# A change to a kernel

A Trainium2 kernel in Tile. Each change is traced through the code before it is run; then its result is given, and at the end why.

## The inputs

From the reference program:

~~~python
D_MODEL = 1024
BATCH = 1
SEQ = 1024
DEPTH = 2
N_META = 16
HEAD_DIM = 64
A_Q_HEADS = D_MODEL // HEAD_DIM
A_KV_HEADS = A_Q_HEADS // 4
IDX_HEADS = 8
IDX_DIM = 64
B_HEADS = D_MODEL // HEAD_DIM
D_FF = 4 * D_MODEL
BLOCK = 128
TOPK_MAX = 256
ROPE_THETA = 10000.0
EPS = 1e-6
N_A = DEPTH // 2
N_B = DEPTH - N_A
A_Q_W = A_Q_HEADS * HEAD_DIM
A_KV_W = A_KV_HEADS * HEAD_DIM
IDX_Q_W = IDX_HEADS * IDX_DIM
A_SPLITS = (A_Q_W, A_Q_W + A_KV_W, A_Q_W + 2 * A_KV_W,
            A_Q_W + 2 * A_KV_W + IDX_Q_W, A_Q_W + 2 * A_KV_W + IDX_Q_W + IDX_DIM)
A_IN_W = A_SPLITS[-1] + IDX_HEADS
B_W = B_HEADS * HEAD_DIM
KV_IN_W = 2 * B_W + B_HEADS
kernel_name = "yoco_dsa_fox_hybrid"
_drawn_inputs = setup_inputs
def setup_inputs(seed: int = 0) -> dict:
    key = jax.random.key(seed)
    ks = jax.random.split(key, 18)
    def dense(k, shape, fan_in, scale=1.0):
        return jax.random.normal(k, shape, jnp.float32) * (scale * fan_in ** -0.5)
    def gain(k, shape):
        return 1.0 + 0.02 * jax.random.normal(k, shape, jnp.float32)
    kv_kv = dense(ks[11], (D_MODEL, 2 * B_W), D_MODEL)
    kv_f = dense(ks[17], (D_MODEL, B_HEADS), D_MODEL, 0.25)
    return {
        "x": jax.random.normal(ks[0], (BATCH, SEQ, D_MODEL), jnp.float32),
        "meta_tokens": jax.random.normal(ks[1], (N_META, D_MODEL), jnp.float32),
        "attn_norm": gain(ks[2], (DEPTH, D_MODEL)),
        "mlp_norm": gain(ks[3], (DEPTH, D_MODEL)),
        "mlp_w1": dense(ks[4], (DEPTH, D_MODEL, D_FF), D_MODEL),
        "mlp_w2": dense(ks[5], (DEPTH, D_FF, D_MODEL), D_FF),
        "a_w_in": dense(ks[6], (N_A, D_MODEL, A_IN_W), D_MODEL),
        "a_q_gain": gain(ks[7], (N_A, HEAD_DIM)),
        "a_k_gain": gain(ks[8], (N_A, HEAD_DIM)),
        "a_w_out": dense(ks[9], (N_A, A_Q_W, D_MODEL), A_Q_W),
        "kv_norm": gain(ks[10], (D_MODEL,)),
        "kv_w": jnp.concatenate([kv_kv, kv_f], axis=1),
        "kv_f_bias": jax.random.uniform(ks[12], (B_HEADS,), jnp.float32, 1.0, 4.0),
        "kv_k_gain": gain(ks[13], (HEAD_DIM,)),
        "b_w_q": dense(ks[14], (N_B, D_MODEL, B_W), D_MODEL),
        "b_q_gain": gain(ks[15], (N_B, HEAD_DIM)),
        "b_w_out": dense(ks[16], (N_B, B_W, D_MODEL), B_W),
    }
def setup_inputs(seed=0):
    import zlib
    import numpy as np
    out = dict(_drawn_inputs(seed))
    spreads = {}
    factors = {'attn_norm': 3.578,
     'a_q_gain': 8.0,
     'a_k_gain': 8.0,
     'kv_norm': 8.0,
     'kv_k_gain': 8.0,
     'b_q_gain': 8.0}
    for name, (base, spread) in spreads.items():
        noise = np.random.default_rng([zlib.crc32(name.encode()), seed]).standard_normal(out[name].shape)
        drawn = base * np.exp(spread * noise) if base else spread * noise
        out[name] = __import__('jax').numpy.asarray(drawn.astype(out[name].dtype))
    for name, factor in factors.items():
        out[name] = (out[name] * factor).astype(out[name].dtype)
    return out
~~~

## The kernel

This version passes the check below. Parts that the changes do not touch are left out, as marked.

~~~python
import math
from contextlib import ExitStack
from itertools import islice
import concourse.bass as bass
import concourse.tile as tile
from concourse import mybir
from concourse.masks import make_identity
from concourse._compat import with_exitstack
F32 = mybir.dt.float32
F32R = mybir.dt.float32r
I32 = mybir.dt.int32
AF = mybir.ActivationFunctionType
OP = mybir.AluOpType
PSUM = bass.MemoryType.PSUM
P = 128
D = 1024
NK = D // P
SEQ = 1024
NMETA = 16
T = SEQ + NMETA
NB = SEQ // P
NW = NB + 1
HD = 64
AH = 16
AG = 4
IH = 8
FF = 4096
TOPK = 256
EPS = 1e-6
NEG = -1.0e30
FAR = -3.0e38
BIG = 2.0 ** 100
QW, KW = 1024, 256
CH_A = ((0, 348), (348, 346), (694, 346))
CH_Q = ((NMETA, 342), (NMETA + 342, 342), (NMETA + 684, 340))
CH_B = ((NMETA, 512), (NMETA + 512, 512))
CH_V = ((0, NMETA + 256), (NMETA + 256, 256), (NMETA + 512, 256), (NMETA + 768, 256))
SQW = 348
LOOKB = 2
PACE = 1.0
LAGB = (6, 3)
FILLS = (5, 10, 7, 8)
BPB = (2, 2, 1, 1, 2, 2, 1, 1)
L = [NMETA + P * (b + 1) for b in range(NB)]
SC_OFF = {}
_o = 0
for _b in range(1, NB):
    SC_OFF[_b] = _o
    _o += L[_b]
SC_W = _o
WIN = [(0, NMETA)] + [(NMETA + P * b, P) for b in range(NB)]
ACT_SET = (2, 3, 5, 6)
LAG = 2
def chunks_of(n):
    parts = -(-n // 512)
    size = -(-n // parts)
    size += size % 2
    out, s = [], 0
    while s < n:
        out.append((s, min(size, n - s)))
        s += size
    return out
@with_exitstack
def trunk(ctx: ExitStack, tc: tile.TileContext, x, meta_tokens, attn_norm, mlp_norm, mlp_w1, mlp_w2,
# ... lines 65 to 70 left out
    cst = ctx.enter_context(tc.tile_pool(name="cst", bufs=1))
    ps = ctx.enter_context(tc.tile_pool(name="ps", bufs=1, space=PSUM))
    wp = ctx.enter_context(tc.tile_pool(name="wp", bufs=2))
    big = ctx.enter_context(tc.tile_pool(name="big", bufs=1))
    n_ps = [0]
    def bank(tag="ps"):
        n_ps[0] += 1
        return ps.tile([P, 512], F32, tag=tag, name=f"ps{n_ps[0]}", bufs={"ps": 4, "pt": 3, "po": 1}[tag])
    nc.scalar.preload_act_table_set("natural_log_exp_and_others")
    ident = cst.tile([P, P], F32, name="ident")
    make_identity(nc, ident)
    sel = cst.tile([P, P], F32, name="sel")
# ... lines 83 to 85 left out
    sel2 = cst.tile([P, 2], F32, name="sel2")
# ... lines 87 to 89 left out
    ones = cst.tile([P, P], F32, name="ones")
    nc.vector.memset(ones, 1.0 / D)
    eps = cst.tile([P, 1], F32, name="eps")
    nc.vector.memset(eps, EPS)
    gains = cst.tile([P, 6], F32, name="gains")
    for i, g in enumerate((a_q_gain[0], a_k_gain[0], kv_k_gain, b_q_gain[0])):
        for half in range(2):
            nc.sync.dma_start(gains[HD * half:HD * half + HD, i:i + 1], g.rearrange("(p o) -> p o", o=1))
    G_AQ, G_AK, G_BK, G_BQ = (gains[:, i:i + 1] for i in range(4))
    ng = cst.tile([P, 4, NK], F32, name="ng")
    for i, g in enumerate((mlp_norm[0], mlp_norm[1], kv_norm, attn_norm[1])):
        nc.sync.dma_start(ng[:, i, :], g.rearrange("(k p) -> p k", p=P), allow_slow_non_contiguous=True)
    def copy(dst, src, scale=1.0):
        nc.scalar.activation(dst, src, AF.Copy, scale=scale)
    def f32(ap):
        return ap.bitcast(F32)
    def split(hi, lo, src, pool=False):
        copy(hi, src)
        (nc.gpsimd if pool else nc.vector).tensor_tensor(lo, src, f32(hi), OP.subtract)
    n_w = [0]
    def w_tiles():
        n_w[0] += 1
        i = n_w[0]
        return (wp.tile([P, NK, P], F32, tag="wr", name=f"wr{i}"), wp.tile([P, NK, P], F32R, tag="wh", name=f"wh{i}"),
                wp.tile([P, NK, P], F32R, tag="wl", name=f"wl{i}"))
    def weights(w, c0, n, r0=0, gain=None, pool=False):
        raw, wh, wl = w_tiles()
        nc.sync.dma_start(raw[:, :, 0:n], w[r0:r0 + D, c0:c0 + n].rearrange("(k p) m -> p k m", p=P))
        if gain is not None:
            nc.gpsimd.tensor_tensor(raw[:, :, 0:n], raw[:, :, 0:n],
                                    gain.rearrange("p (k o) -> p k o", o=1).to_broadcast([P, NK, n]), OP.mult)
        split(wh[:, :, 0:n], wl[:, :, 0:n], raw[:, :, 0:n], pool)
        return wh, wl
    def wide_weights(w, c0, gain=None):
        out_ = []
        for half in range(2):
            raw, wh, wl = (t.rearrange("p k m -> p (k m)").rearrange("p (k m) -> p k m", k=NK // 2) for t in w_tiles())
            nc.sync.dma_start(raw, w[half * 512:half * 512 + 512, c0:c0 + 256].rearrange("(k p) m -> p k m", p=P))
            if gain is not None:
                g = gain[:, 4 * half:4 * half + 4]
                nc.gpsimd.tensor_tensor(raw, raw, g.rearrange("p (k o) -> p k o", o=1).to_broadcast([P, NK // 2, 256]),
                                        OP.mult)
            split(wh, wl, raw)
            out_.append((wh, wl))
        return out_
    def gemm(w, c0, n, xh, xl, chunks, evac, r0=0, gain=None, pool=False):
        wh, wl = weights(w, c0, n, r0, gain, pool)
        outs = [bank("pt" if n_w[0] % 2 else "ps") for _ in chunks]
        for k in range(NK):
            for j, (a, b) in enumerate(((wh, xh), (wh, xl), (wl, xh))):
                for o, (s, m) in zip(outs, chunks):
                    nc.tensor.matmul(o[0:n, 0:m], a[:, k, 0:n], b[:, k, s:s + m],
                                     start=(k == 0 and j == 0), stop=(k == NK - 1 and j == 2))
            if k == NK - 1:
                evac([(o, s, m) for o, (s, m) in zip(outs, chunks)])
            yield
    def gemm_c(w, c0, n, xh, xl, chunks, evac, gain=None, pool=False, fine=False):
        wh, wl = weights(w, c0, n, 0, gain, pool)
        post = None
        for s, m in chunks:
            o = bank()
            for k in range(NK):
                for j, (a, b) in enumerate(((wh, xh), (wh, xl), (wl, xh))):
                    nc.tensor.matmul(o[0:n, 0:m], a[:, k, 0:n], b[:, k, s:s + m],
                                     start=(k == 0 and j == 0), stop=(k == NK - 1 and j == 2))
                if fine and k in (2, 5):
                    if post is not None:
                        post()
                        post = None
                    yield
            if post is not None:
                post()
            post = evac(o, s, m)
            yield
        if post is not None:
            post()
    def gemm_v(w, c0, xh, xl, evac, gain=None):
        ws = wide_weights(w, c0, gain)
        for t, (t0, n) in enumerate(WIN):
            o = bank()
            for half, (wh, wl) in enumerate(ws):
                for k in range(NK // 2):
                    for j, (a, b) in enumerate(((xh, wh), (xl, wh), (xh, wl))):
                        nc.tensor.matmul(o[:, 0:256], a[:, 4 * half + k, t0:t0 + P], b[:, k, :],
                                         start=(half == 0 and k == 0 and j == 0),
                                         stop=(half == 1 and k == NK // 2 - 1 and j == 2))
            evac(t, n, o)
            yield
    def weave(*gs):
        live = [[g[0], g[1], 0, g[2] if len(g) > 2 else 1.0] for g in gs]
        while live:
            x = min(live, key=lambda q: (q[2] + 0.5) / q[1] * q[3])
            if next(x[0], "end") == "end":
                live.remove(x)
            x[2] += 1
    def run(g):
        for _ in g:
            pass
    def pump(g, n):
        for _ in range(n):
            if next(g, "end") == "end":
                return False
        return True
    def chain(*gs):
        for g in gs:
            yield from g
    def alternate(a, b):
        live = True
        while live:
            live = False
            for g in (a, b):
                if next(g, "end") != "end":
                    live = True
                    yield
    def merge(a, na, b, nb):
        live = True
        while live:
            live = pump(a, na) | pump(b, nb)
    def newton(y, v, y2):
        nc.vector.scalar_tensor_tensor(y2, v, -0.5 * EPS, y2, OP.add, OP.mult)
        nc.vector.scalar_tensor_tensor(y, y2, 1.5, y, OP.add, OP.mult)
    def rsqrt_small(v, y, y2):
        nc.scalar.activation(y2, v, AF.Ln)
        nc.scalar.activation(y, y2, AF.Exp, scale=-0.5)
        nc.vector.tensor_tensor(y2, y, y, OP.mult)
        nc.vector.tensor_tensor(y2, y2, v, OP.mult)
        nc.vector.tensor_scalar(y2, y2, -0.5, 1.5, OP.mult, OP.add)
        nc.vector.tensor_tensor(y, y, y2, OP.mult)
    n_hn = [0]
    HW_ = 348
    def head_norm(hp, o, s, m, gain, dst, sqt, nb, ee=None):
        n_hn[0] += 1
        i = n_hn[0]
        src = o[:, 0:m]
        sq = sqt[:, 0:m]
        nc.scalar.activation(sq, src, AF.Square)
        return lambda: head_norm_rest(hp, i, src, sq, s, m, gain, dst, nb, ee)
    def head_norm_rest(hp, i, src, sq, s, m, gain, dst, nb, ee):
# ... lines 228 to 230 left out
        ln = hp.tile([P, HW_], F32, tag="ln", name=f"ln{i}", bufs=1)[:, 0:m]
        y = hp.tile([P, HW_], F32, tag="y", name=f"y{i}", bufs=1)[:, 0:m]
# ... lines 233 to 247 left out
    FULL = [P, NK, T]
    s3 = big.tile([P, IH, T], F32R, tag="A", name="qis")
    scb = big.tile(FULL, F32, tag="B", name="sc")
    sc = scb.rearrange("p k t -> p (k t)")
    spare = sc[:, SC_W:]
    eqb, rank = spare[:, 0:T], spare[:, T:2 * T]
# ... lines 254 to 257 left out
    def scs(b):
        return sc[:, SC_OFF[b]:SC_OFF[b] + L[b]]
    att_in = tc.alloc_tile_pool(name="att_in", bufs=1, reuse_waits="tile")
    tri = att_in.tile([P, P], F32, name="tri")
# ... lines 262 to 264 left out
    va = att_in.tile([P, NW, AG, P], F32R, name="va")
    ka = att_in.tile([P, AG // 2, T], F32, name="ka")
    s8 = att_in.tile([P, 3, NW * AH], F32, name="s8")
    xp = tc.alloc_tile_pool(name="xp", bufs=1)
    xh = xp.tile(FULL, F32R, name="xh")
    xl = xp.tile(FULL, F32R, name="xl")
    def x_rows(t):
        return meta_tokens if t == 0 else x[P * (t - 1):P * t, :]
    with tc.tile_pool(name="p0", bufs=6) as p0:
        gB = p0.tile([P, D], F32, name="gB", bufs=1)
        for t, (t0, n) in enumerate(WIN):
            xt = p0.tile([P, D], F32, tag="xt", name=f"xt{t}")
# ... lines 277 to 279 left out
            sq = p0.tile([P, D], F32, tag="xsq", name=f"xsq{t}", bufs=1)
            st = p0.tile([P, 4], F32, tag="st", name=f"st{t}")
# ... lines 282 to 289 left out
            for c in range(2):
                pt = bank().rearrange("p (j q) -> p j q", j=4)
                for j in range(4):
                    k = 4 * c + j
                    nc.tensor.transpose(pt[:, j, 0:n], xt[0:n, k * P:(k + 1) * P], ident[0:n, 0:n])
                split(xh[:, 4 * c:4 * c + 4, t0:t0 + n], xl[:, 4 * c:4 * c + 4, t0:t0 + n], pt[:, :, 0:n])
    w_in = a_w_in[0]
    with tc.tile_pool(name="inw", bufs=2, reuse_waits="tile") as iw:
        rc = iw.tile([P, T], F32, name="rc", bufs=1)
        rs = iw.tile([P, T], F32, name="rs", bufs=1)
        nc.sync.dma_start(rc, rope_cos)
        nc.sync.dma_start(rs, rope_sin)
        def rope(src, dst, rows, name):
            rot = iw.tile([P, T], F32, tag="rot", name=f"rot{name}", bufs=1)
            for q in range(0, rows, 32):
                o = q ^ 32
                nc.sync.dma_start(rot[q:q + 32], src[o:o + 32])
            nc.gpsimd.tensor_tensor(rot[0:rows], rot[0:rows], rs[0:rows], OP.mult)
            nc.gpsimd.tensor_tensor(src[0:rows], src[0:rows], rc[0:rows], OP.mult)
            nc.vector.tensor_tensor(dst, src[0:rows], rot[0:rows], OP.add)
        trifar = iw.tile([P, P], F32, name="trifar", bufs=1)
# ... lines 311 to 313 left out
        kih = iw.tile([P, T], F32R, name="kih", bufs=1)
        kil = iw.tile([P, T], F32R, name="kil", bufs=1)
        wsg = iw.tile([P, NB, IH], F32, name="wsg", bufs=1)
        wab = iw.tile([P, NB, IH], F32, name="wab", bufs=1)
        raws = {}
        def raw_tile(name, s):
            if s == 0:
                raws[name] = iw.tile([P, T], F32, tag="raw", name=f"raw_{name}")
            return raws[name]
        def ends(s):
            return s == CH_A[-1][0]
        def ki_evac(o, s, m):
# ... lines 326 to 330 left out
            rope(raw, raw[0:HD], HD, "ki")
            split(kih[0:HD], kil[0:HD], raw[0:HD])
            nc.sync.dma_start(f32(kih[HD:P]), f32(kih[0:HD]))
            nc.sync.dma_start(f32(kil[HD:P]), f32(kil[0:HD]))
            wt = bank()
            for b in range(1, NB):
                t0 = NMETA + P * b
                nc.tensor.transpose(wt[:, b * IH:b * IH + IH], wi[:, t0:t0 + P], ident[0:IH, 0:IH])
            wv = wt[:, IH:NB * IH].rearrange("p (b h) -> p b h", h=IH)
            nc.vector.tensor_scalar(wsg[:, 1:], wv, 0.0, 2.0, OP.is_ge, OP.mult)
            nc.vector.tensor_scalar(wsg[:, 1:], wsg[:, 1:], -1.0, None, OP.add)
            nc.vector.scalar_tensor_tensor(wab[:, 1:], wv, IH ** -0.5 * HD ** -0.5, wsg[:, 1:], OP.mult, OP.mult)
        def qi_evac(mi):
            def evac(o, s, m):
                raw = raw_tile(f"qi{mi}", s)
                copy(raw[:, s:s + m], o[:, 0:m])
                if not ends(s):
                    return
                rope(raw, raw, P, f"qi{mi}")
                e, o = 2 * mi, 2 * mi + 1
                copy(s3[0:HD, e], raw[0:HD])
                copy(s3[HD:P, o], raw[HD:P])
                nc.vector.tensor_tensor(s3[HD:P, e], raw[0:HD], f32(s3[0:HD, e]), OP.subtract)
                nc.vector.tensor_tensor(s3[0:HD, o], raw[HD:P], f32(s3[HD:P, o]), OP.subtract)
            return evac
        def k_evac(mi):
            def evac(o, s, m):
                raw = raw_tile(f"k{mi}", s)
                rest = head_norm(iw, o, s, m, G_AK, raw, sqa[:, s:], 1)
                def post():
                    rest()
                    if ends(s):
                        rope(raw, ka[:, mi], P, f"k{mi}")
                return post
            return evac
        def v_evac(t, n, o):
            split(va[0:n, t, :, 0:HD], va[0:n, t, :, HD:P], o[0:n, 0:KW].rearrange("p (g d) -> p g d", d=HD))
        rqb, qas = [], []
        def q_evac(mi):
            def evac(o, s, m):
                raw = raw_tile(f"q{mi}", s)
                nc.scalar.activation(sqa[:, s:s + m], o[:, 0:m], AF.Square)
                copy(raw[:, s:s + m], o[:, 0:m], G_AQ)
                if not ends(s):
                    return
                for t, (t0, n) in enumerate(WIN):
                    nc.tensor.matmul(rqb[0][:, t * AH + 2 * mi:t * AH + 2 * mi + 2], sqa[:, t0:t0 + P], sel2,
                                     start=True, stop=True)
                if mi == 0:
                    qas.append(big.tile(FULL, F32, tag="A", name="qa"))
                rope(raw, qas[0][:, mi], P, f"q{mi}")
            return evac
        def scores(b):
            sb = scs(b)
            t0 = NMETA + P * b
            for h in range(IH):
                for s, m in chunks_of(L[b]):
                    o = bank()
                    nc.tensor.matmul(o[:, 0:m], s3[:, h, t0:t0 + P], kih[:, s:s + m], start=True, stop=False)
                    nc.tensor.matmul(o[:, 0:m], s3[:, h, t0:t0 + P], kil[:, s:s + m], start=False, stop=True)
                    tm = iw.tile([P, 456], F32, tag="tm", name=f"tm{b}_{h}_{s}", bufs=2)
                    nc.scalar.activation(tm[:, 0:m], o[:, 0:m], AF.Relu, scale=wab[:, b, h:h + 1])
                    if h == 0:
                        nc.vector.tensor_scalar(sb[:, s:s + m], tm[:, 0:m], wsg[:, b, h:h + 1], None, OP.mult)
                    else:
                        nc.vector.scalar_tensor_tensor(sb[:, s:s + m], tm[:, 0:m], wsg[:, b, h:h + 1],
                                                       sb[:, s:s + m], OP.mult, OP.add)
                if h % 2:
                    yield
            nc.vector.tensor_tensor(sb[:, L[b] - P:], sb[:, L[b] - P:], trifar, OP.add)
        cand = iw.tile([P, 2, NB], I32, name="cand", bufs=1)
        flip = iw.tile([P, NB], I32, name="flip", bufs=1)
        cnt = iw.tile([P, 2, NB], F32, name="cnt", bufs=1)
        dlt = iw.tile([P, NB], I32, name="dlt", bufs=1)
        one = iw.tile([P, NB], I32, name="one", bufs=1)
        lim = iw.tile([P, NB], F32, name="lim", bufs=1)
        for b in range(1, NB):
            nc.vector.memset(lim[:, b:b + 1], float(L[b] - 2 * TOPK + 1 if b in ACT_SET else L[b] - TOPK))
        def count(b, dst, th, op):
            nc.vector.tensor_scalar(eqb[:, 0:L[b]], scs(b), th, None, op, OP.add, accum_out=dst[:, b:b + 1])
        def threshold(b0, b1):
            bs = slice(b0, b1)
            on_act = [b for b in range(b0, b1) if b in ACT_SET]
            on_dve = [b for b in range(b0, b1) if b not in ACT_SET]
            for b in range(b0, b1):
                count(b, cnt[:, 0], 0.0, OP.is_ge)
            nc.vector.tensor_scalar(dlt[:, bs], cnt[:, 0, bs], float(TOPK), -1.0, OP.is_lt, OP.mult)
            nc.vector.tensor_scalar(cand[:, 0, bs], dlt[:, bs], 1 << 30, None, OP.bitwise_xor)
            nc.vector.tensor_scalar(one[:, bs], dlt[:, bs], 2.0, 1.0, OP.mult, OP.add)
            yield
            cur = 0
            for bit in range(30, -1, -1):
                nxt = (1 << (bit - 1)) if bit else 0
                cf = cand[:, cur].bitcast(F32)
                for b in on_act:
                    nc.scalar.activation(ajunk[:, 0:L[b]], scs(b), AF.Sign, bias=cf[:, b:b + 1], scale=-1.0,
                                         accum_out=cnt[:, cur, b:b + 1])
                nc.vector.tensor_scalar(flip[:, bs], cand[:, cur, bs], nxt, None, OP.bitwise_xor)
                for b in on_dve:
                    count(b, cnt[:, cur], cf[:, b:b + 1], OP.is_lt)
                nc.vector.tensor_tensor(dlt[:, bs], cnt[:, cur, bs], lim[:, bs], OP.is_gt)
                nc.vector.scalar_tensor_tensor(cand[:, 1 - cur, bs], dlt[:, bs], bit, flip[:, bs],
                                               OP.logical_shift_left, OP.bitwise_xor)
                cur = 1 - cur
                yield
            up = cand[:, 1 - cur]
            nc.vector.tensor_tensor(up[:, bs], cand[:, cur, bs], one[:, bs], OP.add)
            for b in range(b0, b1):
                count(b, cnt[:, 0], up.bitcast(F32)[:, b:b + 1], OP.is_ge)
            nc.vector.tensor_scalar(dlt[:, bs], cnt[:, 0, bs], float(TOPK), None, OP.is_ge)
            nc.vector.tensor_tensor(one[:, bs], one[:, bs], dlt[:, bs], OP.mult)
            nc.vector.tensor_tensor(cand[:, cur, bs], cand[:, cur, bs], one[:, bs], OP.add)
            th = cand[:, cur].bitcast(F32)
            yield
            for b in range(b0, b1):
                mask(b, th)
                yield
        def mask(b, th):
            sb = scs(b)
            n = L[b]
            t = th[:, b:b + 1]
            count(b, cnt[:, 0], t, OP.is_gt)
            nc.vector.tensor_scalar(eqb[:, 0:n], sb, t, None, OP.is_equal)
            nc.vector.tensor_tensor_scan(rank[:, 0:n], eqb[:, 0:n], eqb[:, 0:n], 0.0, OP.add, OP.max)
            nc.vector.tensor_scalar(cnt[:, 1, b:b + 1], cnt[:, 0, b:b + 1], -1.0, float(TOPK), OP.mult, OP.add)
            nc.vector.scalar_tensor_tensor(eqb[:, 0:n], rank[:, 0:n], cnt[:, 1, b:b + 1], eqb[:, 0:n],
                                           OP.is_le, OP.mult)
            nc.vector.scalar_tensor_tensor(rank[:, 0:n], sb, t, eqb[:, 0:n], OP.is_gt, OP.add)
            nc.gpsimd.tensor_scalar(sb, rank[:, 0:n], -NEG, NEG, OP.mult, OP.add)
            nc.gpsimd.tensor_tensor(sb[:, n - P:], sb[:, n - P:], tri, OP.add)
        def a_gemm(c0, n, evac):
            return gemm_c(w_in, c0, n, xh, xl, CH_A, evac, pool=True)
        run(a_gemm(QW + 2 * KW + 512, HD + IH, ki_evac))
        for mi in range(IH // 2):
            run(a_gemm(QW + 2 * KW + mi * P, P, qi_evac(mi)))
        run(chain(*[a_gemm(QW + mi * P, P, k_evac(mi)) for mi in range(2)]))
        weave((chain(*[scores(b) for b in range(1, 5)]), 16), (gemm_v(w_in, QW + KW, xh, xl, v_evac), 9))
        rqb.append(bank())
        thr = threshold(1, 5)
        weave((chain(*[scores(b) for b in range(5, NB)]), 12),
              (chain(*[a_gemm(mi * P, P, q_evac(mi)) for mi in range(2)]), 6), (thr, 37))
        if "sc" in dbg:
            nc.sync.dma_start(dbg["sc"], sc[:, 0:SC_W])
        weave((threshold(5, NB), 36), (chain(*[a_gemm(mi * P, P, q_evac(mi)) for mi in range(2, QW // P)]), 18))
        qa = qas[0]
        rv, ry, ry2 = (s8[:, i] for i in range(3))
        nc.vector.tensor_scalar(rv, rqb[0][:, 0:NW * AH], EPS, None, OP.add)
        rsqrt_small(rv, ry, ry2)
        nc.vector.tensor_scalar(rv, ry, HD ** -0.5, None, OP.mult)
        nc.vector.tensor_scalar(ry2, ry, -(HD ** -0.5), None, OP.mult)
        sp8, sn8 = rv, ry2
        nc.vector.memset(bias0[:, 0:NMETA], 0.0)
        nc.vector.tensor_copy(bias0[:, NMETA:L[0]], tri)
    xp.release()
    if "qa" in dbg:
        nc.sync.dma_start(dbg["qa"], qa)
        nc.sync.dma_start(dbg["ka"], ka)
        nc.sync.dma_start(dbg["bias"], sc[:, 0:SC_W])
    with tc.tile_pool(name="atw", bufs=2, reuse_waits="tile") as aw:
        ks = aw.tile([P, AG, 2, T], F32R, name="ks", bufs=1)
        for g in range(AG):
            p0_, p1_ = HD * (g % 2), HD * (g % 2) + HD
            o0, o1 = HD - p0_, P - p0_
            split(ks[p0_:p1_, g, 0], ks[p0_:p1_, g, 1], ka[p0_:p1_, g // 2])
            nc.sync.dma_start(f32(ks[o0:o1, g]), f32(ks[p0_:p1_, g]))
        def q_stack(t0, name):
            qs = aw.tile([P, AH, P], F32R, tag="qs", name=f"qs{name}")
            qb = qa[:, :, t0:t0 + P]
            copy(qs[0:HD, 0::2], qb[0:HD])
            copy(qs[HD:P, 1::2], qb[HD:P])
            nc.gpsimd.tensor_tensor(qs[HD:P, 0::2], qb[0:HD], f32(qs[0:HD, 0::2]), OP.subtract)
            nc.gpsimd.tensor_tensor(qs[0:HD, 1::2], qb[HD:P], f32(qs[HD:P, 1::2]), OP.subtract)
            return qs
        def pv_out(po, g, t0, n, name):
            pov = po[:, 0:4 * n].rearrange("p (i e q) -> p i e q", i=2, e=2)
            for c0, e in ((0, 0), (HD, 1)):
                dst = qa[c0:c0 + HD, 2 * g:2 * g + 2, t0:t0 + n]
                copy(dst, pov[HD - c0:P - c0, :, e])
                nc.vector.tensor_tensor(dst, dst, pov[c0:c0 + HD, :, e], OP.add)
        def meta_block():
            qs = q_stack(0, "m")
            o = bank()
            M = NMETA
            for h in range(AH):
                for v in range(2):
                    nc.tensor.matmul(o[:, h * M:h * M + M], qs[:, h, :], ks[:, h // 4, v, 0:M],
                                     start=(v == 0), stop=(v == 1))
            pm = aw.tile([M, AH * M + P], F32, name="pm", bufs=1)
            nc.vector.memset(pm, 0.0)
            p3 = pm[:, 0:AH * M].rearrange("p (h s) -> p h s", s=M)
            o3 = o[0:M, 0:AH * M].rearrange("p (h s) -> p h s", s=M)
            st = aw.tile([M, 2, AH], F32, name="stm", bufs=1)
            tb = tri[0:M, 0:M].rearrange("p (o s) -> p o s", o=1).to_broadcast([M, AH, M])
            def bc(a):
                return a.rearrange("p (h o) -> p h o", o=1).to_broadcast([M, AH, M])
            nc.vector.tensor_tensor(p3, o3, bc(sp8[0:M, 0:AH]), OP.mult)
            nc.vector.tensor_tensor(p3, p3, tb, OP.add)
            nc.vector.reduce_max(st[:, 0], p3, axis=mybir.AxisListType.X)
            nc.vector.tensor_tensor(p3, p3, bc(st[:, 0]), OP.subtract)
            nc.scalar.activation(p3, p3, AF.Exp)
            nc.vector.reduce_sum(st[:, 1], p3, axis=mybir.AxisListType.X)
            nc.vector.reciprocal(st[:, 1], st[:, 1])
            nc.vector.tensor_tensor(p3, p3, bc(st[:, 1]), OP.mult)
            pt = bank()
            for h in range(AH):
                nc.tensor.transpose(pt[:, h * M:h * M + M], pm[:, h * M:h * M + P], ident[0:M, 0:M])
            th = aw.tile([M, 2, AH * M], F32R, name="thm", bufs=1)
            split(th[:, 0], th[:, 1], pt[0:M, 0:AH * M])
            for g in range(AG):
                po = bank()
                for v in range(2):
                    nc.tensor.matmul(po[:, 0:4 * M], va[0:M, 0, g, :], th[:, v, 4 * g * M:4 * g * M + 4 * M],
                                     start=(v == 0), stop=(v == 1))
                pv_out(po, g, 0, M, f"m{g}")
        pbuf = [aw.tile([P, T], F32, name=f"pb{i}", bufs=1) for i in range(8)]
        pbuf += [spare[:, i * T:i * T + T] for i in range(2)] + [ka[:, i] for i in range(2)]
        n_p = [0]
        def unit(b, g, qs, pr):
            n = L[b]
            bias = bias0 if b == 0 else scs(b)
            cs = chunks_of(n)
            mx = aw.tile([P, 4, 4], F32, tag="mx", name=f"mx{b}_{g}")
            nm = aw.tile([P, 4, 4], F32, tag="nm", name=f"nm{b}_{g}", bufs=3)
            w = (b + 1) * AH + 4 * g
            for j in range(4):
                h = 4 * g + j
                pj = pbuf[n_p[0] % len(pbuf)]
                n_p[0] += 1
                pr.append(pj)
                for ci, (s, m) in enumerate(cs):
                    o = bank()
                    for v in range(2):
                        nc.tensor.matmul(o[:, 0:m], qs[:, h, :], ks[:, g, v, s:s + m], start=(v == 0), stop=(v == 1))
                    dst = nm[:, 0, j:j + 1] if ci == len(cs) - 1 else mx[:, j, ci:ci + 1]
                    nc.vector.tensor_tensor_reduce(pj[:, s:s + m], o[:, 0:m], bias[:, s:s + m], 1.0,
                                                   2.0 * NEG if ci == 0 else mx[:, j, ci - 1:ci], OP.add, OP.max, dst)
                    yield
                if j % 2:
                    pair = slice(j - 1, j + 1)
                    nc.vector.tensor_tensor(nm[:, 1, pair], nm[:, 0, pair], sn8[:, w + j - 1:w + j + 1], OP.mult)
                    for i in (j - 1, j):
                        nc.scalar.activation(pr[i][:, 0:n], pr[i][:, 0:n], AF.Exp, bias=nm[:, 1, i:i + 1],
                                             scale=sp8[:, w + i:w + i + 1], accum_out=nm[:, 2, i:i + 1])
                    nc.vector.reciprocal(nm[:, 3, pair], nm[:, 2, pair])
                    for i in (j - 1, j):
                        nc.gpsimd.tensor_scalar(pr[i][:, 0:n], pr[i][:, 0:n], nm[:, 3, i:i + 1], 0.0, OP.mult, OP.add)
                    yield
        LOOK = 2
        def pv_stream(units):
            steps = [(b, g, pr, kb) for b, g, pr in units for kb in range(b + 2)]
            ths = {}
            def front(i):
                b, g, pr, kb = steps[i]
                rows = NMETA if kb == 0 else P
                c0 = 0 if kb == 0 else NMETA + P * (kb - 1)
                pt = bank("pt")
                for j in range(4):
                    nc.tensor.transpose(pt[:, j * P:j * P + P], pr[j][:, c0:c0 + P], ident)
                th = aw.tile([P, 2, 512], F32R, tag="th", name=f"th{b}_{g}_{kb}", bufs=3)
                split(th[0:rows, 0], th[0:rows, 1], pt[0:rows])
                ths[i] = th
            for i in range(LOOK):
                front(i)
            for i, (b, g, pr, kb) in enumerate(steps):
                if i + LOOK < len(steps):
                    front(i + LOOK)
                if kb == 0:
                    po = bank("po")
                rows = NMETA if kb == 0 else P
                th = ths.pop(i)
                for v in range(2):
                    nc.tensor.matmul(po, va[0:rows, kb, g, :], th[0:rows, v], start=(kb == 0 and v == 0),
                                     stop=(kb == b + 1 and v == 1))
                if kb == b + 1:
                    pv_out(po, g, NMETA + P * b, P, f"{b}_{g}")
                yield
        meta_block()
        units = [(b, g, []) for b in range(NB) for g in range(AG)]
        pvs = pv_stream(units)
        n_s = {}
        for u, (b, g, pr) in enumerate(units):
            if g == 0:
                qs = q_stack(NMETA + P * b, str(b))
            if u < LAG:
                run(unit(b, g, qs, pr))
            else:
                bp = units[u - LAG][0]
                weave((unit(b, g, qs, pr), 4 * len(chunks_of(L[b])) + 2), (islice(pvs, bp + 2), bp + 2))
        run(pvs)
    att_in.release()
    if "att" in dbg:
        nc.sync.dma_start(dbg["att"], qa)
    ep = tc.alloc_tile_pool(name="ep", bufs=1, reuse_waits="tile")
    def feed(h, mi, gain, s0, xh, xl, acc, name):
        sl = h[:, mi, s0:]
        if gain is None:
            split(xh[:, mi, s0:], xl[:, mi, s0:], sl)
        else:
            g = gain[:, mi:mi + 1]
            copy(xh[:, mi, s0:], sl, g)
# ... lines 631 to 633 left out
        else:
            sq = ep.tile([P, T], F32, tag="sq", name=f"fsq{name}{mi}")
            nc.scalar.activation(sq[:, s0:], sl, AF.Square)
            nc.gpsimd.tensor_tensor(acc[:, s0:], acc[:, s0:], sq[:, s0:], OP.add)
    def mean_square(acc, chunks):
        for s, m in chunks:
            ss = bank()
            nc.tensor.matmul(ss[:, 0:m], ones, acc[:, s:s + m], start=True, stop=True)
            nc.vector.tensor_scalar(acc[:, s:s + m], ss[:, 0:m], EPS, None, OP.add)
    def project_out(att, w, h, chunks, s0, xh, xl, acc, gain, resid, name):
        with tc.tile_pool(name=f"op{name}", bufs=1, reuse_waits="tile") as op:
            ah = op.tile(FULL, F32R, name=f"ah{name}")
            al = op.tile(FULL, F32R, name=f"al{name}")
            for k in range(NK):
                split(ah[:, k, s0:], al[:, k, s0:], att[:, k, s0:])
            if resid is not None:
                resid(op)
            def out_evac(mi):
                def evac(outs):
                    for o, s, m in outs:
                        nc.vector.tensor_tensor(h[:, mi, s:s + m], h[:, mi, s:s + m], o[:, 0:m], OP.add)
                    feed(h, mi, gain, s0, xh, xl, acc, name)
                return evac
            run(chain(*[gemm(w, mi * P, P, ah, al, chunks, out_evac(mi)) for mi in range(NK)]))
    def x_transposed(op):
        for t, (t0, n) in enumerate(WIN):
            xt = op.tile([P, D], F32, tag="xt2", name=f"xt2{t}", bufs=3)
            nc.sync.dma_start(xt[0:n], x_rows(t))
            for c in range(2):
                pt = bank().rearrange("p (j q) -> p j q", j=4)
                for j in range(4):
                    k = 4 * c + j
                    nc.tensor.transpose(pt[:, j, 0:n], xt[0:n, k * P:(k + 1) * P], ident[0:n, 0:n])
                copy(ht[:, 4 * c:4 * c + 4, t0:t0 + n], pt[:, :, 0:n])
    ht = big.tile(FULL, F32, tag="B", name="ht")
    xh = big.tile(FULL, F32R, tag="A", name="xh0")
    xl = ep.tile(FULL, F32R, tag="xl", name="xl0")
    acc = ep.tile([P, T], F32, tag="acc", name="acc0")
    project_out(qa, a_w_out[0], ht, CH_A, 0, xh, xl, acc, ng[:, 0], x_transposed, "a")
    if "h1" in dbg:
        nc.sync.dma_start(dbg["h1"], ht)
    def mlp(h, layer, chunks, s0, xh, xl, acc, after):
        w1, w2 = mlp_w1[layer], mlp_w2[layer]
        with tc.tile_pool(name=f"mlp{layer}", bufs=2, reuse_waits="tile") as mp:
            rh = mp.tile(FULL, F32R, name=f"rh{layer}", bufs=1)
            rl = mp.tile(FULL, F32R, name=f"rl{layer}", bufs=1)
            mean_square(acc, chunks)
            r2 = mp.tile([P, T], F32, name=f"r2{layer}", bufs=1)
            for s, m in chunks:
                nc.vector.reciprocal(r2[:, s:s + m], acc[:, s:s + m])
            acc2 = ep.tile([P, T], F32, tag="acc", name=f"acc{layer + 1}") if layer == 0 else None
            def up_evac(c, mi):
                def evac(outs):
                    for o, s, m in outs:
                        r = mp.tile([P, 512], F32, tag="r", name=f"r{layer}{c}{mi}_{s}")
                        nc.scalar.activation(r[:, 0:m], o[:, 0:m], AF.Relu)
                        nc.gpsimd.tensor_tensor(r[:, 0:m], r[:, 0:m], r[:, 0:m], OP.mult)
                        split(rh[:, mi, s:s + m], rl[:, mi, s:s + m], r[:, 0:m])
                return evac
            def down_evac(c, mi):
                last = c == FF // D - 1
                def evac(outs):
                    for o, s, m in outs:
                        u = mp.tile([P, 512], F32, tag="u", name=f"u{layer}{c}{mi}_{s}")
                        nc.vector.tensor_tensor(u[:, 0:m], o[:, 0:m], r2[:, s:s + m], OP.mult)
                        (nc.vector if last else nc.gpsimd).tensor_tensor(h[:, mi, s:s + m], h[:, mi, s:s + m],
                                                                         u[:, 0:m], OP.add)
                    if last and layer == 0:
                        after(mp, mi, acc2)
                return evac
            for c in range(FF // D):
                run(chain(*[gemm(w1, c * D + mi * P, P, xh, xl, chunks, up_evac(c, mi)) for mi in range(NK)]))
                for mi in range(NK):
                    g = gemm(w2, mi * P, P, rh, rl, chunks, down_evac(c, mi), r0=c * D)
                    if layer and c == FF // D - 1 and mi:
                        pump(g, 5)
                        after(mp, mi - 1, None)
                    run(g)
            if layer:
                after(mp, NK - 1, None)
        return acc2
    xb = {}
    def to_b(mp, mi, acc2):
        if mi == 0:
            xb["h"] = big.tile(FULL, F32R, tag="A", name="xhb")
            xb["l"] = ep.tile(FULL, F32R, tag="xl", name="xlb")
        feed(ht, mi, None, 0, xb["h"], xb["l"], acc2, "b")
# ... lines 721 to 723 left out
    xh, xl = xb["h"], xb["l"]
    hsp = tc.dram_tile([P, NK, T], F32, name="hsp")
    nc.sync.dma_start(hsp, ht)
    cdr = tc.dram_tile([AH, T], F32, name="cdr")
    G_KV, G_ATT = ng[:, 2], ng[:, 3]
    with tc.tile_pool(name="bw", bufs=2, reuse_waits="tile") as bw:
        mean_square(vb_, CH_A)
        rt = bw.tile([P, 3, NW], F32, name="rt", bufs=1)
# ... lines 732 to 740 left out
        cq = bw.tile([P, NB, AH], F32, name="cq", bufs=1)
        sqb = ep.tile([P, T], F32, tag="sq", name="sqb")
        def f_evac(outs):
            z = bw.tile([P, T], F32, tag="kr", name="z")
            c8 = bw.tile([P, T], F32, tag="kr", name="c8")
            fb = bw.tile([P, 1], F32, name="fb", bufs=1)
# ... lines 747 to 766 left out
        def sq_tile():
            i = n_hn[0] % 2
            return sqb[:, i * SQW:i * SQW + SQW]
        def bk_evac(mi):
            def evac(o, s, m):
                if s == 0:
                    kr[mi] = bw.tile([P, T], F32, tag="kr", name=f"kr{mi}")
                return head_norm(bw, o, s, m, G_BK, kr[mi], sq_tile(), 2, vb_)
            return evac
        vst = {}
        def bv_evac(t):
            def evac(o, s, m):
                if s == 0:
                    vst[t] = bw.tile([P, NW, 2, P], F32R, tag="bvs", name=f"bvs{t}")
                raw = sqb[:, 2 * SQW:2 * SQW + m]
                copy(raw, o[:, 0:m])
                return lambda: v_rest(t, raw, s, m)
            return evac
        def v_rest(t, raw, s, m):
                pt = bank().rearrange("p (j q) -> p j q", j=4)
                ws = [(w, t0, n) for w, (t0, n) in enumerate(WIN) if s <= t0 < s + m]
                for j, (w, t0, n) in enumerate(ws):
                    nc.tensor.transpose(pt[0:n, j, :], raw[:, t0 - s:t0 - s + n], ident)
                for j, (w, t0, n) in enumerate(ws):
                    src = pt[0:n, j].rearrange("p (i d) -> p i d", i=2)
                    hi, lo = vst[t][0:n, w, :, 0:HD], vst[t][0:n, w, :, HD:P]
                    copy(hi, src, rtok[0:n, w:w + 1])
                    nc.vector.scalar_tensor_tensor(lo, src, rtok[0:n, w:w + 1], f32(hi), OP.mult, OP.subtract)
        qb_ = big.tile(FULL, F32, tag="B", name="qb")
        def bq_evac(mi):
            def evac(o, s, m):
                return head_norm(bw, o, s, m, G_BQ, qb_[:, mi], sq_tile(), 2, vb_)
            return evac
        def q_gemm(t):
            return gemm_c(b_w_q[0], t * P, P, xh, xl, CH_Q, bq_evac(t), gain=G_ATT, fine=True)
        def k_gemm(t):
            return gemm_c(kv_w, t * P, P, xh, xl, CH_A, bk_evac(t), gain=G_KV, fine=True)
        def v_gemm(t):
            return gemm_c(kv_w, D + t * P, P, xh, xl, CH_V, bv_evac(t), gain=G_KV, fine=True)
        def qkv(t):
            return chain(q_gemm(t), k_gemm(t), v_gemm(t))
# ... lines 808 to 813 left out
        def stage_0(h):
            t = h // 2
            a0, a1 = HD * (h % 2), HD * (h % 2) + HD
            o0, o1 = HD - a0, P - a0
            ks = bw.tile([P, 2, K0], F32R, tag="bk0", name=f"bk0{h}")
            split(ks[a0:a1, 0], ks[a0:a1, 1], kr[t][a0:a1, 0:K0])
            nc.sync.dma_start(f32(ks[o0:o1]), f32(ks[a0:a1]))
            cb = bw.tile([P, T], F32, tag="bcb", name=f"bcb{h}", bufs=1)
            nc.sync.dma_start(cb, cdr[h:h + 1, :].to_broadcast([P, T]))
            return ks, cb, stage_q(h, 0)
        def stage_1(h):
            t = h // 2
            a0, a1 = HD * (h % 2), HD * (h % 2) + HD
            o0, o1 = HD - a0, P - a0
            ks = bw.tile([P, 2, 512], F32R, tag="bk1", name=f"bk1{h}", bufs=1)
            split(ks[a0:a1, 0], ks[a0:a1, 1], kr[t][a0:a1, K0:])
            nc.sync.dma_start(f32(ks[o0:o1]), f32(ks[a0:a1]))
            return ks, stage_q(h, 1)
        def stage_q(h, half):
            a0, a1 = HD * (h % 2), HD * (h % 2) + HD
            o0, o1 = HD - a0, P - a0
            qs = bw.tile([P, 512], F32R, tag=f"bq{half}", name=f"bq{h}_{half}", bufs=1)
            q = qb_[a0:a1, h // 2, NMETA + 512 * half:NMETA + 512 * half + 512]
            copy(qs[a0:a1], q)
            nc.vector.tensor_tensor(qs[o0:o1], q, f32(qs[a0:a1]), OP.subtract)
            return qs
        def fox_unit(h, half, st, pr):
            mx = bw.tile([P, 4, 4], F32, tag="bmx", name=f"bmx{h}_{half}")
            nm = bw.tile([P, 4, 4], F32, tag="bnm", name=f"bnm{h}_{half}", bufs=3)
            cb = st[0][1]
            qs = st[half][-1]
            for j in range(4):
                b = 4 * half + j
                n = L[b]
                pj = bw.tile([P, n], F32, tag=f"bp{b}", name=f"bp{b}_{h}", bufs=BPB[b])
# ... lines 849 to 876 left out
        def fox_stream(units):
            steps = [(h, half, pr, kb) for h, half, pr in units for kb in range(4 * half + 5)]
            ths = {}
            def front(i):
                h, half, pr, kb = steps[i]
                rows = NMETA if kb == 0 else P
                c0 = 0 if kb == 0 else NMETA + P * (kb - 1)
                j0 = max(0, kb - 1 - 4 * half)
                pt = bank("pt")
                for j in range(j0, 4):
                    nc.tensor.transpose(pt[:, j * P:j * P + P], pr[j][:, c0:c0 + P], ident)
                th = bw.tile([P, 2, 512], F32R, tag="bth", name=f"bth{h}_{half}_{kb}", bufs=LOOKB + 1)
                split(th[0:rows, 0, j0 * P:], th[0:rows, 1, j0 * P:], pt[0:rows, j0 * P:])
                ths[i] = th, rows, j0
# ... lines 891 to 909 left out
        units = [(h, half, []) for h in range(AH) for half in range(2)]
        pvs = fox_stream(units)
# ... lines 912 to 914 left out
        for u, (h, half, pr) in enumerate(units):
# ... lines 916 to 936 left out
    h2 = big.tile(FULL, F32, tag="A", name="h2")
    nc.sync.dma_start(h2[:, :, NMETA:], hsp[:, :, NMETA:])
    xl = ep.tile(FULL, F32R, tag="xl", name="xl1")
    acc = ep.tile([P, T], F32, tag="acc", name="acc9")
    xh = big.tile(FULL, F32R, tag="B", name="xh1")
    project_out(qb_, b_w_out[0], h2, CH_B, NMETA, xh, xl, acc, ng[:, 1], None, "o")
    def to_out(mp, mi, _):
        ot = mp.tile([P, NB, P], F32, tag="ot", name=f"ot{mi}")
        for half in range(2):
            pt = bank()
            for j in range(4):
                t0 = NMETA + P * (4 * half + j)
                nc.tensor.transpose(pt[:, j * P:j * P + P], h2[:, mi, t0:t0 + P], ident)
            copy(ot[:, 4 * half:4 * half + 4], pt.rearrange("p (j q) -> p j q", j=4))
        nc.sync.dma_start(out[:, mi * P:mi * P + P].rearrange("(b p) d -> p b d", p=P), ot)
    mlp(h2, 1, CH_B, NMETA, xh, xl, acc, to_out)
    ep.release()
_INS = ["x", "meta_tokens", "attn_norm", "mlp_norm", "mlp_w1", "mlp_w2", "a_w_in", "a_q_gain", "a_k_gain",
        "a_w_out", "kv_norm", "kv_w", "kv_f_bias", "kv_k_gain", "b_w_q", "b_q_gain", "b_w_out"]
_OUT = (1, 1024, 1024)
def rope_tables():
    import numpy as np
    half = HD // 2
    inv = np.float32(1.0) / np.power(10000.0, np.arange(0, HD, 2) / HD).astype(np.float32)
    ang = (np.arange(T, dtype=np.float32)[None, :] * inv[:, None]).astype(np.float64)
    cos, sin = np.cos(ang).astype(np.float32), np.sin(ang).astype(np.float32)
    c = np.concatenate([cos] * 4, axis=0)
    s = np.concatenate([-sin, sin] * 2, axis=0)
    assert c.shape == (4 * half, T)
    return np.ascontiguousarray(c), np.ascontiguousarray(s)
def kernel(**inputs):
# ... lines 968 to 976 left out
    for name, a in named:
        arrays[f"in_{name}_dram"] = a
        args.append(nc.dram_tensor(f"in_{name}_dram", a.shape, _mybir.dt.from_np(a.dtype), kind="ExternalInput").ap())
    args.append(nc.dram_tensor("out_0_dram", _OUT, _mybir.dt.float32, kind="ExternalOutput").ap())
# ... lines 981 to 985 left out
~~~

## The check

Each version is built for the chip and then run in the instruction-level simulator with its race detector on. The run must end, and the outputs must be finite and agree with the reference within bounds. A version can fail by a data race, a semaphore race, a deadlock, NaN or inf, wrong values, a read of memory that it has not written, or a refusal by the build. The simulator fills memory that was never written with NaN and refuses most reads of bytes that still belong to an earlier tile. Tile gives a tile its slot at its first write; tiles of one tag take their slots in the order in which the code first writes them, while other ready work may be reordered; a deadlock over slots is found when the kernel is built.

## Change 1, to the kernel above

~~~diff
--- before.py
+++ after.py
@@ -51,6 +51,8 @@
 WIN = [(0, NMETA)] + [(NMETA + P * b, P) for b in range(NB)]
 ACT_SET = (2, 3, 5, 6)
 LAG = 2
+THR_Q = 16
+THR_A = (1, 1, 1, 1, 1)
 def chunks_of(n):
     parts = -(-n // 512)
     size = -(-n // parts)
@@ -398,12 +400,12 @@
                 if h % 2:
                     yield
             nc.vector.tensor_tensor(sb[:, L[b] - P:], sb[:, L[b] - P:], trifar, OP.add)
-        cand = iw.tile([P, 2, NB], I32, name="cand", bufs=1)
-        flip = iw.tile([P, NB], I32, name="flip", bufs=1)
-        cnt = iw.tile([P, 2, NB], F32, name="cnt", bufs=1)
-        dlt = iw.tile([P, NB], I32, name="dlt", bufs=1)
-        one = iw.tile([P, NB], I32, name="one", bufs=1)
-        lim = iw.tile([P, NB], F32, name="lim", bufs=1)
+        cand = att_in.tile([P, 2, NB], I32, name="cand")
+        flip = att_in.tile([P, NB], I32, name="flip", bufs=1)
+        cnt = att_in.tile([P, 2, NB], F32, name="cnt", bufs=1)
+        dlt = att_in.tile([P, NB], I32, name="dlt", bufs=1)
+        one = att_in.tile([P, NB], I32, name="one", bufs=1)
+        lim = att_in.tile([P, NB], F32, name="lim", bufs=1)
         for b in range(1, NB):
             nc.vector.memset(lim[:, b:b + 1], float(L[b] - 2 * TOPK + 1 if b in ACT_SET else L[b] - TOPK))
         def count(b, dst, th, op):
@@ -471,7 +473,8 @@
               (chain(*[a_gemm(mi * P, P, q_evac(mi)) for mi in range(2)]), 6), (thr, 37))
         if "sc" in dbg:
             nc.sync.dma_start(dbg["sc"], sc[:, 0:SC_W])
-        weave((threshold(5, NB), 36), (chain(*[a_gemm(mi * P, P, q_evac(mi)) for mi in range(2, QW // P)]), 18))
+        thr = threshold(5, NB)
+        weave((islice(thr, THR_Q), THR_Q), (chain(*[a_gemm(mi * P, P, q_evac(mi)) for mi in range(2, QW // P)]), 18))
         qa = qas[0]
         rv, ry, ry2 = (s8[:, i] for i in range(3))
         nc.vector.tensor_scalar(rv, rqb[0][:, 0:NW * AH], EPS, None, OP.add)
@@ -488,11 +491,12 @@
         nc.sync.dma_start(dbg["bias"], sc[:, 0:SC_W])
     with tc.tile_pool(name="atw", bufs=2, reuse_waits="tile") as aw:
         ks = aw.tile([P, AG, 2, T], F32R, name="ks", bufs=1)
-        for g in range(AG):
-            p0_, p1_ = HD * (g % 2), HD * (g % 2) + HD
-            o0, o1 = HD - p0_, P - p0_
-            split(ks[p0_:p1_, g, 0], ks[p0_:p1_, g, 1], ka[p0_:p1_, g // 2])
-            nc.sync.dma_start(f32(ks[o0:o1, g]), f32(ks[p0_:p1_, g]))
+        for i, (s, e) in enumerate(((0, L[1]), (L[1], L[4]), (L[4], T))):
+            for g in range(AG):
+                p0_, p1_ = HD * (g % 2), HD * (g % 2) + HD
+                o0, o1 = HD - p0_, P - p0_
+                split(ks[p0_:p1_, g, 0, s:e], ks[p0_:p1_, g, 1, s:e], ka[p0_:p1_, g // 2, s:e], pool=i > 0)
+                nc.sync.dma_start(f32(ks[o0:o1, g, :, s:e]), f32(ks[p0_:p1_, g, :, s:e]))
         def q_stack(t0, name):
             qs = aw.tile([P, AH, P], F32R, tag="qs", name=f"qs{name}")
             qb = qa[:, :, t0:t0 + P]
@@ -531,11 +535,13 @@
             nc.vector.reduce_sum(st[:, 1], p3, axis=mybir.AxisListType.X)
             nc.vector.reciprocal(st[:, 1], st[:, 1])
             nc.vector.tensor_tensor(p3, p3, bc(st[:, 1]), OP.mult)
+            yield
             pt = bank()
             for h in range(AH):
                 nc.tensor.transpose(pt[:, h * M:h * M + M], pm[:, h * M:h * M + P], ident[0:M, 0:M])
             th = aw.tile([M, 2, AH * M], F32R, name="thm", bufs=1)
             split(th[:, 0], th[:, 1], pt[0:M, 0:AH * M])
+            yield
             for g in range(AG):
                 po = bank()
                 for v in range(2):
@@ -543,7 +549,7 @@
                                      start=(v == 0), stop=(v == 1))
                 pv_out(po, g, 0, M, f"m{g}")
         pbuf = [aw.tile([P, T], F32, name=f"pb{i}", bufs=1) for i in range(8)]
-        pbuf += [spare[:, i * T:i * T + T] for i in range(2)] + [ka[:, i] for i in range(2)]
+        pbuf += [ka[:, i] for i in range(2)] + [spare[:, i * T:i * T + T] for i in range(2)]
         n_p = [0]
         def unit(b, g, qs, pr):
             n = L[b]
@@ -554,7 +560,7 @@
             w = (b + 1) * AH + 4 * g
             for j in range(4):
                 h = 4 * g + j
-                pj = pbuf[n_p[0] % len(pbuf)]
+                pj = pbuf[n_p[0] % (len(pbuf) if b > 4 else 10)]
                 n_p[0] += 1
                 pr.append(pj)
                 for ci, (s, m) in enumerate(cs):
@@ -604,18 +610,25 @@
                 if kb == b + 1:
                     pv_out(po, g, NMETA + P * b, P, f"{b}_{g}")
                 yield
-        meta_block()
+        meta = meta_block()
         units = [(b, g, []) for b in range(NB) for g in range(AG)]
         pvs = pv_stream(units)
-        n_s = {}
+        qs = {0: q_stack(NMETA, "0")}
         for u, (b, g, pr) in enumerate(units):
-            if g == 0:
-                qs = q_stack(NMETA + P * b, str(b))
-            if u < LAG:
-                run(unit(b, g, qs, pr))
-            else:
-                bp = units[u - LAG][0]
-                weave((unit(b, g, qs, pr), 4 * len(chunks_of(L[b])) + 2), (islice(pvs, bp + 2), bp + 2))
+            if g == 1 and b + 1 < NB:
+                qs[b + 1] = q_stack(NMETA + P * (b + 1), str(b + 1))
+            todo = [(unit(b, g, qs[b], pr), 4 * len(chunks_of(L[b])) + 2)]
+            if u >= LAG:
+                n = units[u - LAG][0] + 2
+                todo.append((islice(pvs, n), n))
+            if b < 5:
+                n = min(THR_A[b], 36)
+                todo.append((islice(thr, n), n))
+            weave(*todo)
+            if u == 20 - 1:
+                run(thr)
+            if u in (5, 6, 7):
+                next(meta, None)
         run(pvs)
     att_in.release()
     if "att" in dbg:
~~~

### Trace

1. The hunks, in order.
 - Constants `THR_Q = 16`, `THR_A = (1, 1, 1, 1, 1)`.
 - `cand`, `flip`, `cnt`, `dlt`, `one`, `lim` move from pool `iw` to `att_in`.
 - `threshold(5, NB)` is advanced 16 yields beside the q projections; the rest is left for the attention loop.
 - `ks` is filled in three column ranges, the last two with the subtraction on GpSimd.
 - `meta_block` gains two yields and so becomes a generator.
 - `pbuf` order: eight `pb`, then two `ka`, then two `spare`; for `b <= 4` the index is modulo 10.
 - The unit loop: `q_stack` for the next block at `g == 1`, `thr` woven in for `b < 5`, `run(thr)` at u = 19, one `next(meta, None)` at each of u = 5, 6, 7.

2. Small state tiles. `threshold` now runs after `iw` closes. Its state is in `att_in`, released after the unit loop. The pool grows by under 300 bytes of payload per partition before padding. `eqb` and `rank` are views of `spare` in `big`. `ajunk` is defined in a part left out, so its lifetime is not judged here.

3. Yield count of `threshold(5, 8)`: 1 + 31 + 1 + 3 = 36. `islice(thr, 16)` stops after 16 without drawing a 17th. Units 0 to 19 draw one each, giving 36, and `run(thr)` drains the tail before unit 20, the first reader of `scs(5)`. Before that, units with b in 0..4 read `bias0` and `scs(1..4)`, whose masks were finished by the first `thr`, woven to exhaustion earlier. The split of the search holds.

4. `ks` ranges: L[1] = 272, L[4] = 656, T = 1040, so 0:272, 272:656, 656:1040 cover all columns. The GpSimd subtraction has SBUF operands only (`ka`, `ks`), both on the same 64 partitions, so PSUM is not involved. Each DMA copies both halves of its range to the other 64 partitions after the split. `ka` is overwritten as a probability buffer only at the ninth draw, traced later than these reads, and Tile tracks that dependency. Legal and ordered.

5. Modulo 10 within b <= 4. Unit u takes buffers 4u..4u+3 mod 10, and unit u-2 held 4u+2..4u+5 mod 10, so heads j = 2, 3 of unit u land on `pr[0]`, `pr[1]` of unit u-2. Are those already read? With LOOK = 2 the last `front` of unit u-2 is at slice call bp-1, weave key (bp-0.5)/(bp+2).
 - b = 2, one chunk, six calls: j = 2 is at key 3.5/6 = 0.583; bp = 2 has its last front at 0.375.
 - b = 3, two chunks, ten calls: j = 2 starts at 5.5/10 = 0.55; bp = 3 ends at 0.5.
 - b = 4 with bp = 4 (u = 18, 19): the last front is at 3.5/6 = 0.583, after the first j = 2 chunk at 0.55. That chunk writes columns 0:328; the front for kb = 5 reads 528:656. The second chunk is at 0.65. No byte is lost.

6. The change of modulus at u = 20. Unit 19 draws n_p = 76..79, modulo 10: buffers 6, 7, 8, 9. Unit 20 has b = 5, n_p = 80..83, modulo 12: 8, 9, 10, 11. Buffers 8 and 9 are `ka[:, 0]` and `ka[:, 1]`, holding `pr[2]` and `pr[3]` of unit 19. Has unit 19 been consumed? During u = 20 the slice covers unit 18; the first fronts of unit 19 come at its calls 4 and 5 (keys 0.75 and 0.92), and the rest during u = 21. Unit 20 writes j = 0 at key 0.05 and j = 1 at 0.25. So in program order block 4's heads 14 and 15 are multiplied by probabilities of block 5's heads 12 and 13. Tile orders these accesses faithfully, so this is no race but finite wrong data. A definite fault, if a run gets there.

7. `q_stack` slots. The tile is `aw.tile([P, AH, P], F32R, tag="qs", ...)` with no `bufs`, and the pool has `bufs=2`. First writes in code order:
 - `qs0` before the loop, slot 0; read by units 0..3.
 - `qs1` at u = 1 (`g == 1`), slot 1; read by units 4..7.
 - `qs2` at u = 5, start of the trip (b = 1, g = 1); takes slot 0 once unit 3's matmuls are done; read by units 8..11.
 - `qsm` at u = 5, end of the trip: the first `next(meta, None)` begins `meta_block`, whose first line is `qs = q_stack(0, "m")`.

 `qsm` is the fourth tile. Slot 0 belongs to `qs2` until unit 11 and slot 1 to `qs1` until unit 7. Its first write, `copy(qs[0:HD, 0::2], qb[0:HD])`, must therefore wait at least for the matmuls of units 6 and 7, which are traced after it.

8. Can units 6 and 7 proceed while `qsm` waits? The same first part of `meta_block` takes `o = bank()`, tag `ps`, and first writes it by `nc.tensor.matmul(o[:, h * M:h * M + M], qs[:, h, :], ...)`, which reads `qsm`. Unit 6 then takes its own `o = bank()`, also tag `ps`. Tiles of one tag are first written in code order, so unit 6's bank cannot receive its slot before the meta `o` does. The chain:
 - meta `o` needs `qsm` filled;
 - `qsm` needs the slot of `qs1` (or of `qs2`, which is later still);
 - the release of `qs1` needs unit 6's and unit 7's matmuls on `qs[1]`;
 - those write `ps` tiles behind meta `o`.

 That closes a cycle. Four `ps` slots do not help, because the order within the tag is what holds unit 6, not a shortage of banks. Reordering other ready work does not help either, since every edge is a data dependency, a slot or tag order.

9. Is there an escape through the older code? Before the change `meta_block()` ran whole before `qs0` was made, so at most two stacks were live. In the new loop the prefetch of `qs[b + 1]` at `g == 1` already holds both slots while block b is unfinished, and u = 5 is inside block 1. No line releases `qs1` earlier: `qs[b]` is passed to `unit` for g = 2 and g = 3.

10. Remaining places. The later parts of `meta_block` (u = 6, 7) use `pm`, `thm` and `po = bank()`. `pv_out` for the meta tokens writes `qa[..., 0:16]`, while `q_stack` for a block reads from column 16 up, so those do not meet. `meta` is exhausted by its third `next`, so nothing of it is dropped.

11. Weighing. Two faults stand: the overlap of buffers 8 and 9 at unit 20, giving finite wrong values, and the cycle between tag `qs` and tag `ps` at u = 5. The second exists on every schedule and would be met when slots are allocated at build, before any value is computed. The forecast is that the build should report a deadlock, with the meta query stack waiting for block 1's stack while units 6 and 7 wait behind the meta bank.

Verdict before the run: it deadlocks (chance of passing: 3 in 100).

### Result

The version deadlocked.

~~~text
DeadlockException: Deadlock detected!
Tile wh20_7139 (needed by I-7142, InstActivation from kernel.py::105) is waiting for a slot of tag 'wh' of pool 'wp' (bufs=2); all of that tag's slots are held by wh18_6963, wh19_7050.
Tile wr22_7316 (needed by I-7319, InstDMACopy from kernel.py::119) is waiting for a slot of tag 'wr' of pool 'wp' (bufs=2); all of that tag's slots are held by wr20_7138, wr21_7227.
Tile qsm_3625 (needed by I-3626, InstActivation from kernel.py::105) is waiting for a slot of tag 'qs' of pool 'atw' (bufs=2); all of that tag's slots are held by qs1_3319, qs2_3559.
If the tiles on a line above must be live at the same time, raise bufs= for their tag or give some of them another tag.
  line 994, in kernel: with _tile.TileContext(nc) as tc:
~~~

## Trying a fix

Steps 7 and 8 found it: `qsm_3625` waits behind `qs1_3319` and `qs2_3559` (`qs`, bufs=2); the `wh20` and `wr22` lines are later weights queued behind it. The meta stack must precede `qs2`. Step 6's buffers 8 and 9 need an index shift too.

~~~diff
--- before.py
+++ after.py
@@ -561,5 +561,5 @@
             for j in range(4):
                 h = 4 * g + j
-                pj = pbuf[n_p[0] % (len(pbuf) if b > 4 else 10)]
+                pj = pbuf[(n_p[0] + 2) % len(pbuf) if b > 4 else n_p[0] % 10]
                 n_p[0] += 1
                 pr.append(pj)
@@ -616,4 +616,6 @@
         qs = {0: q_stack(NMETA, "0")}
         for u, (b, g, pr) in enumerate(units):
+            if u in (5, 6, 7):
+                next(meta, None)
             if g == 1 and b + 1 < NB:
                 qs[b + 1] = q_stack(NMETA + P * (b + 1), str(b + 1))
@@ -628,6 +630,4 @@
             if u == 20 - 1:
                 run(thr)
-            if u in (5, 6, 7):
-                next(meta, None)
         run(pvs)
     att_in.release()
~~~

At u = 5 `qsm` now takes the slot of `qs0`, whose readers, units 0 to 3, are already traced; `qs2` follows once the meta matmuls end. No space is added. Unit 20 draws buffers 10, 11, 0, 1 and unit 21 draws 2 to 5, leaving unit 19's 6 to 9 intact. The main remaining risk is the left-out definition of `ajunk`: deferred search steps might overwrite something live, such as `bias0`. Chance of passing: 82 in 100.

The patched version passed the check.

The run confirms that the slot cycle is gone; the patched version was not run on a chip. The patch cures the fault. Its price is one more wait, that of `qs2` for the meta matmuls. No run tested the index shift alone, so its need rests on the count. "The meta stack must precede `qs2`" is too strong: a slot of its own would also break the cycle.

## Why change 1 failed

A tile whose slot can be freed only by work queued behind it never gets that slot. The stated check gives the rule: a slot is given at the first write, and tiles of one tag are first written in code order. The link through tag `ps` comes from the code, not from the message. Before the change `meta_block()` ran whole before block 0's stack existed.

The second fault has another rule: Tile keeps the traced order of conflicting accesses, so bytes of a buffer rewritten before their last read is traced give wrong data and no race. Before the change one modulus of 12 over four draws a unit kept the reuse three units apart throughout.

On a chip. The build stops while the instructions are being ordered, so no program exists and nothing reaches a chip.

The trace in hindsight. The forecast was right. Step 7 decided it by naming the stack that is shut out, and step 8 supplied the cycle; the message confirms the holders but not the `ps` link. Step 6 is false in "probabilities of block 5's heads 12 and 13": unit 20 has g = 0, so these are heads 0 and 1. Its overlap otherwise recounts, with writes at keys 0.05 and 0.25 before the fronts at 0.75 and 0.92. That fault was never run by itself. The patched version lacks it, since unit 20 starts at buffer 10. Step 2 left `ajunk` open because its line is left out; the pass shows no harm from it under the check.

To carry over. When a block that ran first is moved into a loop that prefetches tiles of the same tag, count the tiles of that tag live at its new place, and check whether the readers that must free a slot are traced after it and cannot run before it, be it through another shared tag, as here, or through data that they need from it.
